# A change to a kernel

A Trainium2 kernel in raw Bass. Each change is traced through the code before it is run; then its result is given, and at the end why.

## The inputs

From the reference program:

~~~python
D_MODEL = 1024
BATCH = 1
SEQ = 256
DEPTH = 2
MEM_LEN = 256
EPS = 1e-6
N_EVEN = (DEPTH + 1) // 2
N_ODD = DEPTH // 2
MLSTM_HEADS = 4
MLSTM_DQK = 64
MLSTM_DV = 128
MLSTM_CHUNK = 64
GATE_SOFTCAP = 15.0
SB_HEADS = 4
SB_DH = 128
SB_BLOCK = 128
GDN_HEADS = 8
GDN_DK = 128
GDN_DV = 128
GDN_CONV = 4
GDN_CHUNK = 64
XA_HEADS = 4
XA_DH = D_MODEL // XA_HEADS
D_FF = 4 * D_MODEL
ML_QK = MLSTM_HEADS * MLSTM_DQK
ML_V = MLSTM_HEADS * MLSTM_DV
SB_W = SB_HEADS * SB_DH
AB_SIZES = (ML_QK, ML_QK, ML_V, ML_V, MLSTM_HEADS, MLSTM_HEADS, SB_W, SB_W, SB_W)
AB_IN = sum(AB_SIZES)
AB_OUT = ML_V + SB_W
GDN_QK = GDN_HEADS * GDN_DK
GDN_VW = GDN_HEADS * GDN_DV
GDN_CONV_CH = 2 * GDN_QK + GDN_VW
C_SIZES = (GDN_CONV_CH, GDN_VW, GDN_HEADS, GDN_HEADS)
C_IN = sum(C_SIZES)
HEAD_DIM = 64
ROPE_DIM = HEAD_DIM // 4
ROPE_THETA = 500000.0
N_FOX_HEADS = 8
N_DSA_HEADS = 8
N_MOBA_HEADS = D_MODEL // HEAD_DIM
DSA_KV_RANK = 128
DSA_NOPE_DIM = HEAD_DIM - ROPE_DIM
DSA_V_DIM = HEAD_DIM
def setup_inputs(seed=0):
    out = dict(first_inputs(seed))
    for name, value in second_inputs(seed + 1).items():
        if name != "x":
            out[name + "_2"] = value
    return out
def setup_inputs(seed=0):
    import zlib
    import numpy as np
    out = dict(_drawn_inputs(seed))
    spreads = {}
    factors = {'ab_b_i': 8.0,
     'ab_head_gain': 5.139,
     'c_head_gain': 6.787,
     'xa_norm': 8.0,
     'mem_norm': 8.0,
     'attn_norm_2': 5.035,
     'ffn_norm_2': 4.976,
     'final_norm_2': 2.839,
     'g_ckv_2': 8.0,
     'conv_b_2': 8.0}
    for name, (base, spread) in spreads.items():
        noise = np.random.default_rng([zlib.crc32(name.encode()), seed]).standard_normal(out[name].shape)
        drawn = base * np.exp(spread * noise) if base else spread * noise
        out[name] = jnp.asarray(drawn.astype(out[name].dtype))
    for name, factor in factors.items():
        out[name] = (out[name] * factor).astype(out[name].dtype)
    return out
~~~

## The kernel

This version passes the check below. Parts that the changes do not touch are left out, as marked.

~~~python
from contextlib import ExitStack
import numpy as np
import concourse.bass as bass
from concourse import mybir
F32 = mybir.dt.float32
F32R = mybir.dt.float32r
I32 = mybir.dt.int32
ACT = mybir.ActivationFunctionType
ALU = mybir.AluOpType
AX = mybir.AxisListType.X
P = 128
T = 256
TT = T // P
D = 1024
C = D // P
EPS = 1e-6
BIG = 1e30
TURN = (6.28125, 0.0019350051879882812, 3.0199159819656787e-07)
PI_IN = 3.1415925
PANEL = 8
RING = 6
LEAD = 3
BANKS = 4
ML_H, SB_H, GD_H, XA_H, FOX_H, DSA_H, IDX_H, MOBA_H = 4, 4, 8, 4, 8, 8, 4, 16
FF = 4096
FF2 = 2816
# ... lines 27 to 32 stand in the diff
        plan.append((name, k * m // (P * P * PANEL)))
    add("ab_in", D, 3 * D); add("xk0", D, D); add("ab_out", D, D)
    for l in range(2):
        if l:
            add("c_in", D, 4 * D); add("xk1", D, D); add("c_out", D, D)
        for n in ("xv", "xq", "xo"):
            add(f"{n}{l}", D, D)
        add(f"w1_{l}", D, FF); add(f"w2_{l}", FF, D)
    add("even_in", D, 22 * P); add("even_out", D, D)
    add("up0", D, 2 * FF2); add("down0", FF2, D)
    add("odd_in", D, 3 * D); add("odd_out", D, D)
    add("up1", D, 2 * FF2); add("down1", FF2, D)
    return plan
N_PANELS = sum(n for _, n in stream_plan())
FIRST = {}
for _name, _n in stream_plan():
    FIRST[_name] = FIRST.get("end", 0)
    FIRST["end"] = FIRST[_name] + _n
CONSTS = {}
def _const_columns():
    at = 0
    for name, n in (("inv_freq", 1), ("eps", 1), ("zero", 1), ("ones", T), ("ident", P),
# ... lines 55 to 57 left out
        CONSTS[name] = (at, n)
        at += n
    return at
N_CONST = _const_columns()
SMALLS = {}
def _small_columns():
    at = 0
    for name, n in (("mix_norm", 2 * C), ("xa_norm", 2 * C), ("mem_norm", C), ("mlp_norm", 2 * C), ("final_norm", C),
                    ("attn_norm_2", 2 * C), ("ffn_norm_2", 2 * C), ("final_norm_2", C), ("ab_head_gain", ML_H),
                    ("c_head_gain", 1), ("c_conv_w", 24 * 4), ("conv_w_2", 2 * FF2_C * 3), ("conv_b_2", 2 * FF2_C),
                    ("g_ckv_2", 1), ("ab_b_i", 1), ("ab_b_f", 1), ("c_a_log", 1), ("c_dt_bias", 1), ("b_fox_f_2", 1),
                    ("w_if", C * 8), ("w_ba", C * 16), ("w_fi", C * 12), ("w_uk_2", 4 * P), ("w_uv_2", DSA_H * 64)):
        SMALLS[name] = (at, n)
        at += n
    return at
N_SMALL = _small_columns()
class Counts:
    def __init__(self, eng, sems):
        self.eng, self.sems, self.seen = eng, sems, {}
    def expect(self, name, n=1):
        self.seen[name] = self.seen.get(name, 0) + n
        return self.seen[name]
    def more(self, name, n=1):
        self.eng.wait_ge(self.sems(name), self.expect(name, n))
def build_program(nc, panels, consts_in, smalls_in, x_in, mem_in, pos_in, out):
    with ExitStack() as ctx:
        def sb(name, shape, dt=F32):
            return ctx.enter_context(nc.sbuf_tensor(name, shape, dt))
        sems = {}
        def sem(name):
            if name not in sems:
                sems[name] = ctx.enter_context(nc.semaphore(name))
            return sems[name]
# ... lines 91 to 105 left out
        WORK = 17208
        work, work_r = sb_over("work", "work_parts", [P, WORK], F32, F32R)
        rstd = sb("rstd", [P, 2, 2 * T])
# ... lines 109 to 111 left out
        ps_act = ctx.enter_context(nc.psum_tensor("ps_act", [P, BANKS, 2 * T], F32))
        ps_dve = ctx.enter_context(nc.psum_tensor("ps_dve", [P, BANKS, 2 * T], F32))
        panel_here = [sem(f"panel_here{i}") for i in range(RING)]
        def const(name, rows=P):
            at, n = CONSTS[name]
            return consts[0:rows, at:at + n]
        def small(name, rows=P):
            at, n = SMALLS[name]
            return smalls[0:rows, at:at + n]
# ... lines 121 to 123 left out
        def area(at, *shape, of=None):
            n = int(np.prod(shape))
            assert at + n <= WORK, (at, shape)
            v = (of or work)[:, at:at + n]
            if len(shape) == 2:
                return v.rearrange("p (a b) -> p a b", b=shape[1])
            if len(shape) == 3:
                return v.rearrange("p (a b c) -> p a b c", b=shape[1], c=shape[2])
            return v
        def pair(ap):
            return ap.rearrange("p (a b) -> p a b", b=T)
        def plain(ap):
            return ap.bitcast(F32)
# ... lines 137 to 161 left out
        gd_cols = area(16384, 8, 8)
        gd_row = lambda i: mixT[0:GD_H, (4 + i) % C, :]
        qk_sq = [area(13312 + 512 * i, 2, T) for i in range(2)]
        conv_y = [sq[:, 2 * i:2 * i + 2, :] for i in range(4)]
        gd_gb = [scratch[:, 2 * i:2 * i + 2, :] for i in range(2)]
        gd_dec = [scratch[:, 4 + i, :].rearrange("p (c s) -> p c s", c=2) for i in range(2)]
        gd_eg = [scratch[:, 6, i * P:(i + 1) * P] for i in range(2)]
        gd_kc = [scratch[:, 7, i:i + 1] for i in range(2)]
        ev = area(0, 17, T)
        EV_IQ, EV_IK, EV_KR, EV_CKV, EV_DQ, EV_FQ, EV_FK = 0, 2, 3, 4, 5, 9, 13
        fv = area(4352, 2, 512)
        qlat = area(5376, 8, T)
        olat = area(7424, 8, T)
        ckv_n = area(9472, T)
        ckv_tok = area(9728, 2, P)
        ev_rows = area(9984, 4, T)
        dsa_mask = area(11008, 2, T)
        idx_acc = area(11520, 2, T)
        idx_r = [area(12032 + 512 * i, 2, T) for i in range(2)]
        iw = area(13056, 2, 4)
        top8 = area(13064, 2, 8)
        rope_tmp = sq[:, 2:4, :]
# ... lines 184 to 192 stand in the diff
        angle_i = sb("angle_i", [P, T], I32)
        angle = area(0, 4, T)
        block = ctx.enter_context(nc.Block())
        @block.sync
        def _(sp):
            first = CONSTS["ident"][0]
            sp.dma_start(xT[:, :, :], x_in).then_inc(sem("stream_here"), 16)
            sp.dma_start(consts[:, 0:first], consts_in[:, 0:first]).then_inc(sem("smalls_here"), 16)
            sp.dma_start(angle_i[:, :], pos_in.partition_broadcast(P)).then_inc(sem("smalls_here"), 16)
            sp.dma_start(smalls[:, :], smalls_in).then_inc(sem("smalls_here"), 16)
            for s in range(RING):
                if s == 3:
                    sp.dma_start(consts[:, first:], consts_in[:, first:]).then_inc(sem("consts_here"), 16)
                sp.dma_start(ring[:, s, :], panels[s]).then_inc(panel_here[s], 16)
            sp.dma_start(memn[:, :, :], mem_in).then_inc(sem("memory_here"), 16)
            rounds = N_PANELS // RING
            with sp.Fori(1, rounds) as r:
                for s in range(RING):
                    sp.wait_ge(sem("panels_used"), r * RING + (s + 1 - RING))
                    sp.dma_start(ring[:, s, :], panels[r * RING + s]).then_inc(panel_here[s], 16)
            for n in range(rounds * RING, N_PANELS):
                sp.wait_ge(sem("panels_used"), n + 1 - RING)
# ... lines 215 to 219 left out
        def _(pool):
            def low_part(s, n):
                pool.wait_ge(sem("hi_made"), n + 1)
                pool.tensor_tensor(ring_lo[:, s, :], ring[:, s, :], plain(ring_hi[:, s, :]),
                                   ALU.subtract).then_inc(sem("lo_made"), 1)
# ... lines 225 to 231 left out
        def _(pe):
            told = Counts(pe, sem)
            state = {"head": 0, "block": 0, "used": 0, "act": 0, "dve": 0}
            owner = {"act": [], "dve": []}
            def bank(who, freed_by):
                n = state[who]
                state[who] += 1
                if n >= BANKS:
                    name, value = owner[who][n - BANKS]
                    pe.wait_ge(sem(name), value)
                owner[who].append((freed_by, told.expect(freed_by)))
                return (ps_act if who == "act" else ps_dve)[:, n % BANKS, :]
# ... lines 244 to 246 left out
            def mark(ins, full):
                if full:
                    ins.then_inc(sem(f"{full}_full"), 1)
                elif state["used"]:
                    ins.then_inc(sem("panels_used"), 1)
                    state["used"] -= 1
            def flip(o, a, full=None):
                mark(pe.transpose(o, a, ident[0:a.shape[0], 0:a.shape[0]]), full)
            def weights():
                n, b = divmod(state["block"], PANEL)
                if b == 0:
                    pe.wait_ge(sem("lo_made"), n + 1)
                state["block"] += 1
                return n % RING, slice(b * P, (b + 1) * P), b == PANEL - 1
            def product(o, w, x, start, stop, full, used=0):
                mm(o, w[0], x[0], start, False)
                mm(o, w[0], x[1], False, False)
                state["used"] += used
                mm(o, w[1], x[0], False, stop, full)
            def project(who, freed_by, src, k_chunks, m_tiles, need=None, skip=(), then=None, after=None):
                for m0 in range(0, m_tiles, 2):
                    o = bank(who, freed_by)
                    for m in range(m0, m0 + 2):
                        for k in range(k_chunks):
                            if need and m == 0:
                                need(k)
                            s, cols, ends = weights()
                            if m in skip:
                                state["used"] += ends
                                continue
                            last = k == k_chunks - 1 and (m == m0 + 1 or m + 1 in skip)
                            product(o[:, (m - m0) * T:(m - m0 + 1) * T], (ring_hi[:, s, cols], ring_lo[:, s, cols]),
                                    (src[0][:, k, :], src[1][:, k, :]), k == 0, k == k_chunks - 1,
                                    who if last else None, ends)
                    if then and m0 == 0:
                        then()
                    if after:
                        after(m0 // 2)
            def project_tokens(who, freed_by, src, n_banks):
                for p in range(n_banks):
                    o = bank(who, freed_by)
                    n = state["block"] // PANEL
                    pe.wait_ge(sem("lo_made"), n + 2)
                    state["block"] += 2 * PANEL
                    s = n % RING
                    hi, lo = (r[:, s:s + 2, :].rearrange("p m (k c) -> p m k c", c=P) for r in (ring_hi, ring_lo))
                    for t in range(TT):
                        for k in range(C):
                            end = t == TT - 1 and k == C - 1
                            ts = slice(t * P, (t + 1) * P)
# ... lines 297 to 311 left out
            def pairs_of(name):
                def need(k):
                    if k % 2 == 0:
                        told.more(name)
                return need
            x_parts, mix_parts = (x_hi, x_lo), (mix_hi, mix_lo)
            def softmax_heads(heads, scores, values, causal=True, drained="mix_out"):
                at = {}
                for s in range(heads + 3):
                    if s < heads:
                        scores(s, bank("dve", "smax"))
                    if 2 <= s < heads + 2:
                        h = s - 2
                        o = bank("act", "act_out")
                        at[h] = told.seen["act_out"]
# ... lines 327 to 332 left out
                    if s >= 3:
                        h = s - 3
                        pe.wait_ge(sem("act_out"), at[h])
# ... lines 336 to 341 left out
                            if causal:
                                mm(o[rows, to + P:to + T], v(1), p[:, T:T + P], False, True, last)
                            else:
                                mm(o[rows, to:to + T], v(1), p[:, T:2 * T], False, True, last)
            def out_project():
                project("dve", "resid", mix_parts, C, 8, need=pairs_of("mix_parts"))
            def memory_keys(after=None):
                project("act", "mem_keys", x_parts, C, 8, need=pairs_of("mem_parts"), after=after)
            def xa():
                project_tokens("act", "mem_values", x_parts, 2)
                norm_sums(added=4)
                project_tokens("act", "mem_values", x_parts, 2)
                project("act", "act_out", x_parts, C, 8, need=pairs_of("normed"))
                pe.wait_ge(sem("act_out"), told.seen["act_out"])
                def scores(h, o):
                    for t in range(TT):
                        for c in range(2):
                            mm(o[:, t * T:(t + 1) * T], xq[:, 2 * h + c, t * P:(t + 1) * P], xk[:, 2 * h + c, :],
                               c == 0, c == 1, "dve" if t and c else None)
                def values(h):
                    return [(slice(0, P), c * T, lambda k, c=c: xv[:, k, h * T + c * P:h * T + (c + 1) * P])
                            for c in range(2)]
# ... lines 364 to 376 stand in the diff
            pe.wait_ge(sem("smalls_here"), 48)
            norm_sums()
            def gates_ab():
                o = bank("dve", "gate_sums")
                w_if = small("w_if").rearrange("p (k c) -> p k c", k=C)
                narrow(o[0:ML_H, 0:T], w_if, sq, 0, 4)
                narrow(o[0:ML_H, T:2 * T], w_if, sq, 4, 8, who="dve")
            project("act", "act_out", x_parts, C, 8, need=pairs_of("normed"), then=gates_ab)
            project_tokens("act", "act_out", x_parts, 2)
            def ml_rows(h):
                mm(bank("dve", "ml_d"), sel[0:ML_H, h, :], ab_rows[0:ML_H, 1:3, :], True, True, "dve")
            def ml_scores(h):
                o = bank("dve", "ml_p")
                r = slice(64 * (h % 2), 64 * (h % 2) + 64)
                for j in range(2):
                    mm(o[:, j * T:(j + 1) * T], ml_k[r, h // 2, j * P:(j + 1) * P], ml_q[r, h // 2, :],
                       True, True, "dve" if j else None)
            def ml_out(h):
                pe.wait_ge(sem("ml_p"), h + 1)
                o = bank("dve", "ml_h")
                for j in range(2):
                    mm(o[:, 0:T], ml_v[:, j, h * P:(h + 1) * P], ml_p[h % 2][:, j, :], j == 0, j == 1)
# ... lines 399 to 417 left out
            def mlstm_products(s):
                if s in (2, 3):
                    project_tokens("act", "act_out", x_parts, 1)
                else:
                    project("act", "act_out", x_parts, C, 2)
            sb_at = told.seen["act_out"]
# ... lines 424 to 437 left out
            pe.wait_ge(sem("act_out"), told.seen["act_out"])
# ... lines 439 to 455 left out
            project("dve", "resid", mix_parts, C, 8,
                    need=lambda k: told.more("mix_parts", 3 if k == 0 else 1) if k in (0, 2) else None)
# ... lines 458 to 465 left out
            def head_norm():
                told.more("squared")
                mm(bank("act", "rstd"), ones, qk_sq[state["head"] % 2], True, True, "act")
                state["head"] += 1
            project("dve", "conv", x_parts, C, 24, need=pairs_of("normed"), then=gates_c,
# ... lines 471 to 480 left out
            project("act", "gate", x_parts, C, 8, after=with_gates)
            told.more("qk", GD_H)
            for half in range(2):
                for s in range(HALF + 1):
# ... lines 485 to 487 left out
                    if s:
                        h = half * HALF + s - 1
                        o = bank("dve", "attn")
                        for c in range(2):
                            cs = slice(c * P, (c + 1) * P)
                            mm(o[:, c * T:(c + 1) * T], qkv4[:, 1, h, cs], qkv4[:, 0:2, h, cs], True, True,
# ... lines 494 to 502 left out
                for k in range(LEVELS):
                    y_at = {}
                    for g in range(2):
                        told.more("b_ready")
                        if k == 0:
# ... lines 508 to 510 left out
                            t_at[g] = told.seen["t_ready"]
                        else:
# ... lines 513 to 516 left out
                            y_at[g] = told.seen["y_ready"]
                    for g in range(2 if k else 0):
# ... lines 519 to 529 left out
                        t_at[g] = told.seen["t_ready"]
                pe.wait_ge(sem("t_ready"), told.seen["t_ready"])
                at = {}
                for hh in range(HALF):
# ... lines 534 to 536 left out
                    at[hh] = told.seen["act_out"]
                for hh in range(HALF):
                    pe.wait_ge(sem("act_out"), at[hh])
                    o = bank("act", "act_out")
                    mm(o[:, 0:P], gd_kd[:, 2 * hh, :], gd_y[:, 2 * hh, :], True, True, "act")
                    at[hh] = told.seen["act_out"]
                for hh in range(HALF):
                    pe.wait_ge(sem("act_out"), at[hh])
# ... lines 545 to 547 left out
                    at[hh] = told.seen["act_out"]
                for hh in range(HALF):
                    h = half * HALF + hh
                    pe.wait_ge(sem("act_out"), at[hh])
# ... lines 552 to 555 left out
                for g in range(2):
                    pe.wait_ge(sem("osq"), told.seen["osq"] - 2 + 2 * g)
# ... lines 558 to 573 left out
            project("act", "act_out", x_parts, C, 4, need=pairs_of("normed"), then=gates_even)
            rope_from = told.seen["act_out"]
            project("act", "act_out", x_parts, C, 2, skip=(1,))
            ckv_at = told.seen["act_out"]
# ... lines 578 to 582 left out
            project("act", "act_out", x_parts, C, 4)
            dq_at = told.seen["act_out"]
            pe.wait_ge(sem("roped"), told.seen["roped"])
            for t in range(TT):
                for i in range(2):
                    o = bank("act", "idx_relu")
                    r = slice(64 * i, 64 * i + 64)
# ... lines 590 to 596 left out
            project("act", "act_out", x_parts, C, 8)
            project_tokens("act", "act_out", x_parts, 2)
            rotate(ev[:, EV_DQ:EV_DQ + 2, :], dq_at)
            rotate(ev[:, EV_DQ + 2:EV_DQ + 4, :], dq_at)
            pe.wait_ge(sem("act_out"), told.seen["act_out"])
            told.more("gate_rows")
            def half_rows(h):
                return slice(64 * (h % 2), 64 * (h % 2) + 64)
# ... lines 605 to 613 left out
            pe.wait_ge(sem("roped"), told.seen["roped"])
# ... lines 615 to 623 left out
            pe.wait_ge(sem("act_out"), told.seen["act_out"])
# ... lines 625 to 631 left out
            softmax_heads(DSA_H, dsa_scores, lambda h: [(slice(0, P), 0, lambda k: ckv_tok[:, k, :])], drained="act_out")
            pe.wait_ge(sem("act_out"), told.seen["act_out"])
# ... lines 634 to 640 left out
            project("dve", "moba_qk", x_parts, C, 16, need=pairs_of("stream_parts"),
                    then=lambda: norm_sums(added=4))
            for n in range(8):
                rotate((mo_q if n < 4 else mo_k)[:, 2 * (n % 4):2 * (n % 4) + 2, :], n + 1, "moba_qk")
                if n % 2:
                    project_tokens("act", "act_out", x_parts, 1)
            pe.wait_ge(sem("roped"), told.seen["roped"])
# ... lines 648 to 659 left out
        def _(act):
            told = Counts(act, sem)
            state = {"n": 0, "norm": 0, "split": 0}
            said, last = {}, []
            def tell(ins, name):
                said[name] = said.get(name, 0) + 1
                ins.then_inc(sem(name), 1)
                last[:] = [name]
            def settle():
                if last:
                    act.wait_ge(sem(last[0]), said[last[0]])
            def step(ins):
                tell(ins, "act_step")
                settle()
            def reach(stage, i=0):
                while state["split"] <= min(FIRST[stage] + i + LEAD, N_PANELS - 1):
                    n = state["split"]
                    state["split"] += 1
                    act.wait_ge(panel_here[n % RING], 16 * (n // RING + 1))
                    tell(act.activation(ring_hi[:, n % RING, :], ring[:, n % RING, :], ACT.Copy), "hi_made")
            def take():
                n = state["n"]
                state["n"] += 1
                settle()
                act.wait_ge(sem("act_full"), n + 1)
                return ps_act[:, n % BANKS, :]
            def copy_out(dst, scale=1.0, name="act_out", cols=2 * T, func=ACT.Copy):
                src = take()[:, 0:cols]
# ... lines 688 to 690 left out
            def squares(stage, k, added=0):
                for c in range(0, C, 2):
                    reach(stage, -(-(c + 2) * k // PANEL) - 1)
                    told.more("resid")
                    tell(act.activation(sq[:, c:c + 2, :], xT[:, c:c + 2, :], ACT.Square),
# ... lines 696 to 698 left out
            def rsqrt(cols, mean):
                log_exp()
                o = take()
                r = rstd[:, state["norm"] % 2, 0:cols]
                state["norm"] += 1
                m = meansq[:, (state["norm"] - 1) % 2, 0:cols]
                step(act.activation(m, o[:, 0:cols], ACT.Identity, bias=eps, scale=mean))
                step(act.activation(r, m, ACT.Ln))
                tell(act.activation(r, r, ACT.Exp, scale=-0.5), "rstd")
            def softmax_heads(heads, causal, drain):
                pt_cols = T + P if causal else 2 * T
                for s in range(heads + 3):
                    if s < heads:
                        told.more("smax")
                        for t in range(2):
                            n = (t + 1) * P if causal else T
                            ins = act.activation(probs_sb[s % 3][:, t, 0:n], scores_sb[s % 3][:, t, 0:n], ACT.Exp,
                                                 bias=negmax[s % 3][:, t:t + 1], accum_out=rowsum[s % 3][:, t:t + 1])
# ... lines 717 to 721 left out
            def head_out(h):
                r = slice(64 * (h % 2), 64 * (h % 2) + 64)
                tell(act.activation(mixT[r, h // 2, :], take()[r, 0:T], ACT.Copy), "mix_out")
            def logs(dst, src):
                log_exp()
                step(act.activation(dst, src, ACT.Abs))
                step(act.activation(dst, dst, ACT.Exp, scale=-1.0))
                return act.activation(dst, dst, ACT.Ln, bias=1.0)
            def memory_keys(l, start, stop):
                for p in range(start, stop):
                    reach(f"xk{l}", 2 * p + 1)
                    copy_out(xk[:, 2 * p:2 * p + 2, :], name="mem_keys")
            def xa(l):
                for p in range(4):
                    reach(f"xv{l}", 2 * p + 1)
                    if p == 2:
                        rsqrt(T, 1.0 / D)
                    copy_out(xv[:, :, p * T:(p + 1) * T], name="mem_values")
                for p in range(4):
                    reach(f"xq{l}", 2 * p + 1)
                    copy_out(xq[:, 2 * p:2 * p + 2, :], scale=(D // XA_H) ** -0.5)
# ... lines 743 to 765 stand in the diff
            for c in range(0, C, 2):
                tell(act.activation(sq[:, c:c + 2, :], xT[:, c:c + 2, :], ACT.Square), "squared")
            reach("ab_in", -1)
            rsqrt(T, 1.0 / D)
            told.more("angles")
            act.activation(sinT[:, :], angle[:, 0, :], ACT.Sin)
            tell(act.activation(cosT[:, :], angle[:, 1, :], ACT.Sin), "tables")
            drains = [(sb_q[:, 2 * p:2 * p + 2, :], P ** -0.5) for p in range(2)]
            drains += [(sb_k[:, 2 * p:2 * p + 2, :], 1.0) for p in range(2)]
            drains += [(sb_v[:, :, p * T:(p + 1) * T], 1.0) for p in range(2)]
            for p, (dst, scale) in enumerate(drains):
                reach("ab_in", 2 * p + 1)
                copy_out(dst, scale=scale)
            reach("ab_in", 13)
            copy_out(ml_q)
            r = lambda i: ab_rows[0:ML_H, i, :]
            told.more("gate_sums")
            act.activation(r(3), r(3), ACT.Tanh, scale=1.0 / 15)
            tell(logs(r(5), r(4)), "gate_logs")
            act.wait_ge(sem("memory_here"), 16)
            for c in range(0, C, 2):
                tell(act.activation(sq[:, c:c + 2, :], memn[:, c:c + 2, :], ACT.Square), "squared")
# ... lines 788 to 792 left out
            for s in range(SB_H + 2):
# ... lines 794 to 798 left out
                if s < SB_H:
                    o = pair(take())
                    logs(sb_l[s % 2], o)
                    tell(act.activation(sb_z[s % 2], o, ACT.Copy), "sb_z")
# ... lines 803 to 809 left out
            settle()
# ... lines 811 to 813 left out
            for h in range(ML_H):
                told.more("ml_d")
                for j in range(2):
                    ins = act.activation(ml_w[h % 2][:, j, :], ml_d[h % 2][:, j, :], ACT.Exp,
                                         bias=ab_cols[:, 4 * j + h:4 * j + h + 1])
                tell(ins, "ml_w")
            reach("xk0", 0)
            for g in range(2):
                told.more("ml_h", 2)
                tell(act.activation(sq[:, 2 * g:2 * g + 2, :], hm[:, 2 * g:2 * g + 2, :], ACT.Square), "squared")
# ... lines 824 to 839 left out
            settle()
# ... lines 841 to 844 left out
            def head_squares(h):
                settle()
                tell(act.activation(qk_sq[h % 2], qkv4[:, 0:2, h, :], ACT.Square), "squared")
# ... lines 848 to 872 left out
            for half in range(2):
                for s in range(HALF + 1):
                    if s < HALF:
                        h = half * HALF + s
                        told.more("gb")
                        for c in range(2):
                            act.activation(gd_dec[h % 2][:, c, :], gd_dec[h % 2][:, c, :], ACT.Exp,
                                           bias=gd_cols[:, 4 + c, h:h + 1])
                        act.activation(gd_eg[h % 2], gd_gb[h % 2][:, 0, P:T], ACT.Exp)
                        settle()
                        tell(act.activation(gd_kc[h % 2], gd_cols[:, 0, h:h + 1], ACT.Exp, scale=-1.0,
                                       bias=gd_gb[h % 2][:, 0, P - 1:P]), "decays")
                    if s:
                        hh, h = s - 1, half * HALF + s - 1
                        act.wait_ge(sem("decays"), h + 1)
                        o = take()
                        for j, (dst, scale) in enumerate((
# ... lines 890 to 892 left out
                            ins = act.activation(dst, o[:, j * P:(j + 1) * P], ACT.Copy, scale=scale)
                        tell(ins, "act_out")
                if half == 0:
                    settle()
# ... lines 897 to 901 left out
                for hh in range(HALF):
                    o = take()
                    act.activation(gd_y[:, 2 * hh, :], o[:, 0:P], ACT.Copy)
                    tell(act.activation(gd_y[:, 2 * hh + 1, :], o[:, P:2 * P], ACT.Copy, scale=-1.0), "act_out")
# ... lines 906 to 908 left out
                for hh in range(HALF):
                    h = half * HALF + hh
                    o = take()
                    act.activation(qkv4[:, 2, h, :], o[:, 0:T], ACT.Copy)
                    tell(act.activation(sq[:, 4 + hh, :], o[:, 0:T], ACT.Square), "osq")
# ... lines 914 to 923 left out
            for c in range(0, C, 2):
                told.more("renewed", 2)
                tell(act.activation(sq[:, c:c + 2, :], xT[:, c:c + 2, :], ACT.Square), "squared")
# ... lines 927 to 936 left out
            o = take()
            act.activation(sq[:, 0, :], o[:, 0:T], ACT.Square)
            tell(act.activation(ev[:, EV_CKV, :], o[:, 0:T], ACT.Copy), "act_out")
# ... lines 940 to 971 left out
            for p in range(4):
                reach("odd_in", 2 * p + 17)
                o = pair(take())
                for t in range(TT):
                    ins = act.activation(mo_v[:, t, p * T:(p + 1) * T], o[:, t, :], ACT.Copy, scale=mo_norm[:, t:t + 1])
# ... lines 977 to 983 left out
        def _(dve):
            told = Counts(dve, sem)
            state = {"n": 0, "norm": 0}
            said, last = {}, []
            def tell(ins, name):
                said[name] = said.get(name, 0) + 1
                ins.then_inc(sem(name), 1)
                last[:] = [name]
            def settle():
                if last:
                    dve.wait_ge(sem(last[0]), said[last[0]])
            def step(ins):
                tell(ins, "dve_step")
                settle()
            def take():
                n = state["n"]
                state["n"] += 1
                settle()
                dve.wait_ge(sem("dve_full"), n + 1)
                return ps_dve[:, n % BANKS, :]
            def factors(cols):
                told.more("rstd")
                state["norm"] += 1
                n = (state["norm"] - 1) % 2
# ... lines 1008 to 1019 left out
            def in_parts(hi, lo, x, cs, name):
                settle()
                step(dve.tensor_copy(hi[:, cs, :], x[:, cs, :]))
                tell(dve.tensor_tensor(lo[:, cs, :], x[:, cs, :], plain(hi[:, cs, :]), ALU.subtract), name)
            def norm(gain, x_free=None):
                f = factors(T)
                def whole(c0):
# ... lines 1027 to 1029 left out
                    tell(ins, "dve_step")
# ... lines 1031 to 1034 left out
                for c in range(0, C, 2):
                    if not x_free:
                        whole(c)
                    in_parts(x_hi, x_lo, sq, slice(c, c + 2), "normed")
            def residual(gain=None, add=0):
                def add_squares(c):
                    told.more("to_add")
                    if c:
                        settle()
                        tell(dve.tensor_tensor(sq[:, 0:2, :], sq[:, 0:2, :], sq[:, c:c + 2, :], ALU.add),
                             "squares_added" if c == 2 * add - 2 else "dve_step")
                for c in range(0, C, 2):
                    if c >= 4 and c - 4 < 2 * add:
                        add_squares(c - 4)
                    o = pair(take())
                    tell(dve.tensor_tensor(xT[:, c:c + 2, :], xT[:, c:c + 2, :], o, ALU.add), "resid")
                    if gain is None:
                        continue
                    settle()
# ... lines 1054 to 1056 left out
                    for i in (c, c + 1):
                        ins = dve.scalar_tensor_tensor(x_lo[:, i, :], xT[:, i, :], gain[:, i:i + 1],
                                                       plain(x_hi[:, i, :]), ALU.mult, ALU.subtract)
                    tell(ins, "stream_parts")
                for c in range(C - 4, 2 * add, 2):
                    add_squares(c)
            def mix_parts(drained):
                for c in range(0, C, 2):
                    if drained[c // 2]:
                        told.more("mix_out", drained[c // 2])
                    in_parts(mix_hi, mix_lo, mixT, slice(c, c + 2), "mix_parts")
            def mix_half(p0):
                for c in (2 * p0, 2 * p0 + 2):
                    in_parts(mix_hi, mix_lo, mixT, slice(c, c + 2), "mix_parts")
            def mem_parts():
                for c in range(0, C, 2):
                    in_parts(x_hi, x_lo, memn, slice(c, c + 2), "mem_parts")
            def softmax_heads(heads, mask, causal=True):
                for s in range(heads + 1):
                    if s < heads:
                        o = take()
# ... lines 1078 to 1084 left out
                    if s:
                        h = s - 1
                        told.more("sexp")
                        step(dve.reciprocal(rowsum[h % 3][:, 2:4], rowsum[h % 3][:, 0:2]))
                        for t in range(2):
                            n = (t + 1) * P if causal else T
                            ins = dve.tensor_scalar(probs_sb[h % 3][:, t, 0:n], probs_sb[h % 3][:, t, 0:n],
                                                    rowsum[h % 3][:, 2 + t:3 + t], None, ALU.mult)
                        tell(ins, "pnorm")
            def rope(raw):
                o = pair(take())
                dve.tensor_tensor(rope_tmp, o, spread(sinT[:, :], 2), ALU.mult)
                step(dve.tensor_tensor(raw, raw, spread(cosT[:, :], 2), ALU.mult))
                tell(dve.tensor_tensor(raw, raw, rope_tmp, ALU.add), "roped")
            def causal_mask(name):
                return pair(const(name))
            xa_gain, mlp_gain, ffn_gain = small("xa_norm"), small("mlp_norm"), small("ffn_norm_2")
            zero = const("zero")
            def xa(l):
                norm(xa_gain[:, l * C:(l + 1) * C], ("mem_values", 4))
                softmax_heads(XA_H, pair(zero.broadcast_to((P, TT * T))), causal=False)
                mix_parts([1, 1, 1, 1])
# ... lines 1107 to 1143 stand in the diff
            dve.wait_ge(sem("smalls_here"), 48)
            a = lambda i: angle[:, i, :]
            step(dve.tensor_copy(a(0), angle_i[:, :]))
            step(dve.tensor_scalar(a(0), a(0), const("inv_freq"), None, ALU.mult))
            step(dve.tensor_scalar(a(1), a(0), 1.0 / (2 * np.pi), None, ALU.mult))
            step(dve.tensor_copy(angle_i[:, :], a(1)))
            step(dve.tensor_copy(a(1), angle_i[:, :]))
            for part in TURN:
                step(dve.scalar_tensor_tensor(a(0), a(1), -part, a(0), ALU.mult, ALU.add))
            for _ in range(2):
                step(dve.tensor_scalar(a(1), a(0), float(np.pi), -2 * np.pi, ALU.is_gt, ALU.mult))
                step(dve.tensor_tensor(a(0), a(0), a(1), ALU.add))
                step(dve.tensor_scalar(a(1), a(0), -float(np.pi), 2 * np.pi, ALU.is_lt, ALU.mult))
                step(dve.tensor_tensor(a(0), a(0), a(1), ALU.add))
            step(dve.tensor_scalar(a(1), a(0), float(np.pi / 2), None, ALU.add))
            step(dve.tensor_scalar(a(2), a(1), float(np.pi), -2 * np.pi, ALU.is_gt, ALU.mult))
            step(dve.tensor_tensor(a(1), a(1), a(2), ALU.add))
            step(dve.tensor_scalar(a(0), a(0), PI_IN, -PI_IN, ALU.min, ALU.max))
            tell(dve.tensor_scalar(a(1), a(1), PI_IN, -PI_IN, ALU.min, ALU.max), "angles")
            dve.wait_ge(sem("stream_here"), 16)
            norm(small("mix_norm")[:, 0:C])
            r = lambda i: ab_rows[0:ML_H, i, :]
            told.more("tables")
            o = take()
# ... lines 1168 to 1173 left out
            step(dve.scalar_tensor_tensor(r(0), r(3), 15.0, r(4), ALU.mult, ALU.subtract))
            step(dve.tensor_tensor_scan(r(1), one[0:ML_H, :], r(0), 0.0, ALU.mult, ALU.max))
            tell(dve.scalar_tensor_tensor(r(6), r(4), -1.0, r(1), ALU.mult, ALU.subtract), "gate_scans")
            dve.wait_ge(sem("consts_here"), 16)
            strict, strict01 = causal_mask("strict_t"), causal_mask("strict01_t")
            for s in range(SB_H + 1):
# ... lines 1180 to 1184 left out
                if s:
                    z = sb_z[(s - 1) % 2]
                    o = pair(take())
                    step(dve.tensor_tensor(z, z, o, ALU.subtract))
                    tell(dve.tensor_tensor(z, z, strict, ALU.add), "sb_arg")
            renorm(memn, small("mem_norm"), "memory_normed")
            tell(dve.tensor_copy(ab_cols[:, 0:8], take()[:, 0:8]), "cols")
            causal_t = causal_mask("causal_t")
            def ml_rows(h):
                o = take()
# ... lines 1195 to 1197 left out
            for s in range(ML_H + 1):
                if s + 1 < ML_H:
                    ml_rows(s + 1)
                if s < ML_H:
                    o = pair(take())
                    told.more("ml_w")
                    tell(dve.tensor_tensor(ml_p[s % 2], o, ml_w[s % 2], ALU.mult), "ml_p")
                    in_parts(x_hi, x_lo, memn, slice(2 * s, 2 * s + 2), "mem_parts")
                if s:
                    h = s - 1
                    o = take()
# ... lines 1209 to 1230 left out
            def conv(p):
                if p >= 4:
                    told.more("silu")
                o, y = pair(first if p == 0 else take()), conv_y[p % 4]
# ... lines 1235 to 1246 left out
            first, o = take(), take()
# ... lines 1248 to 1271 left out
            step(dve.tensor_copy(gd_cols[:, 0:4, :], take()[:, 0:32].rearrange("p (a b) -> p a b", b=8)))
# ... lines 1273 to 1277 left out
            def mix_heads(half):
                for g in range(2):
# ... lines 1280 to 1282 left out
                    step(dve.scalar_tensor_tensor(v, v, small("c_head_gain"), pair(f), ALU.mult, ALU.mult))
                    tell(dve.tensor_tensor(mixT[:, h:h + 2, :], v, gate[:, h:h + 2, :], ALU.mult), "mixed")
            for half in range(2):
                for s in range(HALF + 1):
                    if s < HALF:
                        h = half * HALF + s
                        o = take()
                        dve.tensor_copy(gd_gb[h % 2], pair(o))
                        tell(dve.tensor_tensor(gd_dec[h % 2], o[:, 0:T].rearrange("p (c s) -> p c s", c=2),
                                          spread(chunk_mask, 2), ALU.add), "gb")
                    if s:
                        h, hh = half * HALF + s - 1, s - 1
                        o = take().rearrange("p (c a b) -> p c a b", c=2, a=2)
                        told.more("decays")
                        js = slice(2 * hh, 2 * hh + 2)
# ... lines 1298 to 1303 left out
                def cut(k, g):
                    settle()
                    tell(dve.tensor_tensor(gd_b[:, 4 * g:4 * g + 4, :], gd_at[:, 4 * g:4 * g + 4, :],
                                      spread(levels[:, k, :], 4), ALU.mult), "b_ready")
                def renew(m, g):
                    o = take().rearrange("p (j b) -> p j b", b=P)
                    m = m[:, 4 * g:4 * g + 4, :]
                    tell(dve.tensor_tensor(m, m, o, ALU.subtract), "t_ready")
                for g in range(2):
                    cut(0, g)
                for g in range(2):
                    dve.wait_ge(sem("b_ready"), half * 2 * LEVELS + g + 1)
                    o = take().rearrange("p (j b) -> p j b", b=P)
                    gs = slice(4 * g, 4 * g + 4)
                    dve.tensor_tensor(gd_tt[:, gs, :], spread(ident, 4), gd_b[:, gs, :], ALU.subtract)
                    tell(dve.tensor_tensor(gd_t[:, gs, :], spread(ident, 4), o, ALU.subtract), "t_ready")
# ... lines 1320 to 1337 left out
            o = take()
# ... lines 1339 to 1380 left out
            for t in range(TT):
# ... lines 1382 to 1384 left out
                settle()
            for n in range(8):
                raw = (mo_q if n < 4 else mo_k)[:, 2 * (n % 4):2 * (n % 4) + 2, :]
                tell(dve.scalar_tensor_tensor(raw, pair(take()), 0.125 if n < 4 else 1.0, spread(f, 2), ALU.mult,
# ... lines 1389 to 1404 left out
def weight_stream(i):
    wi, e = i["ab_w_in"][0], i["w_in_even_2"][0]
    at = np.cumsum([0, 256, 256, 512, 512, 4, 4, 512, 512, 512])
    mq, mk, mv, mo, _, _, sq_, sk, sv = (wi[:, at[n]:at[n + 1]] for n in range(9))
    at = np.cumsum([0, 512, 512, 512, 8, 512, 128, 16, 256, 64, 4])
    fq, fk, fv, _, dq, ckv, kr, iq, ik, _ = (e[:, at[n]:at[n + 1]] for n in range(10))
    pad = np.zeros((D, 48), e.dtype)
    up = []
    for l in range(2):
        w = i["w_up_2"][l].reshape(D, 2, FF2_C, P).transpose(0, 2, 1, 3)
        up.append(w.reshape(D, 2 * FF2))
    out = {"ab_in": [sq_, sk, sv, mq, mk, mv, mo], "ab_out": [i["ab_w_out"][0]],
# ... lines 1417 to 1419 left out
           "up0": [up[0]], "up1": [up[1]], "down0": [i["w_down_2"][0]], "down1": [i["w_down_2"][1]]}
    for l in range(2):
        for n, name in (("xk", "xa_wk"), ("xv", "xa_wv"), ("xq", "xa_wq"), ("xo", "xa_wo")):
            out[f"{n}{l}"] = [i[name][l]]
        out[f"w1_{l}"], out[f"w2_{l}"] = [i["mlp_w1"][l]], [i["mlp_w2"][l]]
    parts = []
    for name, n in stream_plan():
        b = blocks_of(np.concatenate(out[name], axis=1))
        assert len(b) == n * PANEL, (name, len(b), n)
# ... lines 1429 to 1431 left out
def small_operands(i):
    s = np.zeros((P, N_SMALL), i["x"].dtype)
    def put(name, a):
        at, n = SMALLS[name]
        a = a.reshape(a.shape[0], -1)
        assert a.shape[1] == n, (name, a.shape)
        s[0:a.shape[0], at:at + n] = a
# ... lines 1439 to 1442 left out
    put("conv_w_2", i["conv_w_2"].reshape(2, 3, FF2_C, P).transpose(3, 0, 2, 1))
# ... lines 1444 to 1455 left out
def constants():
    c = np.zeros((P, N_CONST), np.float32)
    def put(name, a):
        at, n = CONSTS[name]
        c[0:a.shape[0], at:at + n] = a.reshape(a.shape[0], n)
# ... lines 1461 to 1510 left out
~~~

## The check

Each version is built for the chip and then run in the instruction-level simulator with its race detector on. The run must end, and the outputs must be finite and agree with the reference within bounds. A version can fail by a data race, a semaphore race, a deadlock, NaN or inf, wrong values, a read of memory that it has not written, or a refusal by the build. The simulator fills memory that was never written with NaN and refuses most reads of bytes that still belong to an earlier tile.

## Change 1, to the kernel above

~~~diff
--- before.py
+++ after.py
@@ -27,6 +27,7 @@
 FF2_C = FF2 // P
 TOPK = 64
 LEVELS = 7
+HIDDEN_FROM = {"w1_0": 2, "w1_1": 0, "up0": 1, "up1": 3}
 def stream_plan():
     plan = []
     def add(name, k, m):
@@ -184,9 +185,8 @@
         mo_q, mo_k, mo_v = area(0, 8, T), area(2048, 8, T), area(4096, 2, D)
         mo_diag, mo_norm = area(6144, P), area(6144 + P, TT)
         xq, xk, xv = area(0, 8, T), area(2048, 8, T), area(4096, TT, D)
-        h_hi, h_lo, hT = area(0, 32, T, of=work_r), area(8192, 32, T, of=work_r), area(8192, 32, T)
-        f_hi, f_lo, ffT = area(0, FF2_C, T, of=work_r), area(5632, FF2_C, T, of=work_r), area(5632, FF2_C, T)
-        ff_gu = [area(11264 + 512 * i, 2, T) for i in range(4)]
+        h_hi, h_lo = area(0, 32, T, of=work_r), area(8192, 32, T, of=work_r)
+        f_hi, f_lo = area(0, FF2_C, T, of=work_r), area(5632, FF2_C, T, of=work_r)
         ff_y = [area(13312 + 256 * i, T) for i in range(4)]
         ff_s = [area(14336 + 256 * i, T) for i in range(4)]
         sel = const("sel", 8).rearrange("p (h c) -> p h c", h=8)
@@ -364,13 +364,17 @@
                 softmax_heads(XA_H, scores, values, causal=False)
                 out_project()
             def mlp():
-                project("dve", "relu", x_parts, C, FF // P, need=pairs_of("stream_parts"),
+                project("dve", "hidden", x_parts, C, FF // P, need=pairs_of("stream_parts"),
                         then=lambda: norm_sums(added=4))
-                project("dve", "resid", (h_hi, h_lo), FF // P, C, need=pairs_of("hidden"))
+                at = told.seen["hidden"] - FF // P // 2
+                project("dve", "resid", (h_hi, h_lo), FF // P, C,
+                        need=lambda k: pe.wait_ge(sem("hidden"), at + k // 2 + 1) if k % 2 == 0 else None)
             def ffn():
-                project("dve", "gate_up", x_parts, C, 2 * FF2_C, need=pairs_of("stream_parts"),
+                project("dve", "ff_hidden", x_parts, C, 2 * FF2_C, need=pairs_of("stream_parts"),
                         then=lambda: norm_sums(added=4))
-                project("dve", "resid", (f_hi, f_lo), FF2_C, C, need=lambda k: told.more("ff_hidden"))
+                at = told.seen["ff_hidden"] - FF2_C
+                project("dve", "resid", (f_hi, f_lo), FF2_C, C,
+                        need=lambda k: pe.wait_ge(sem("ff_hidden"), at + k + 1))
             def rotate(raw, at, made="act_out"):
                 pe.wait_ge(sem(made), at)
                 mm(bank("dve", "roped"), rot, raw, True, True, "dve")
@@ -743,23 +747,33 @@
                 reach(f"xo{l}")
                 softmax_heads(XA_H, False, lambda h: copy_out(mixT[:, 2 * h:2 * h + 2, :], name="mix_out"))
                 squares(f"xo{l}", C, 4)
+            def hidden_bank():
+                n = state["hidden"]
+                state["hidden"] += 1
+                return ps_dve[:, n % BANKS, :]
             def mlp(l):
+                state["hidden"] = HIDDEN_FROM[f"w1_{l}"]
                 reach(f"w1_{l}", 1)
                 rsqrt(T, 1.0 / D)
                 for m in range(0, FF // P, 2):
                     reach(f"w1_{l}", m + 1)
+                    o = hidden_bank()
                     told.more("relu")
                     settle()
-                    step(act.activation(hT[:, m:m + 2, :], hT[:, m:m + 2, :], ACT.Square))
-                    tell(act.activation(h_hi[:, m:m + 2, :], hT[:, m:m + 2, :], ACT.Copy), "hidden_hi")
+                    step(act.activation(o, o, ACT.Square))
+                    tell(act.activation(h_hi[:, m:m + 2, :], pair(o), ACT.Copy), "hidden_hi")
                 squares(f"w2_{l}", FF // P, 3)
             def ffn(l):
+                state["hidden"] = HIDDEN_FROM[f"up{l}"]
                 reach(f"up{l}", 1)
                 rsqrt(T, 1.0 / D)
                 for m in range(FF2_C):
                     reach(f"up{l}", 2 * m + 1)
+                    u = hidden_bank()[:, T:2 * T]
                     told.more("taps")
                     tell(act.activation(ff_s[m % 4], ff_y[m % 4], ACT.Silu), "ff_silu")
+                    told.more("ff_gated")
+                    tell(act.activation(f_hi[:, m, :], u, ACT.Copy), "ff_hi")
                 squares(f"down{l}", FF2_C, 3 if l else 4)
             log_exp()
             act.wait_ge(sem("stream_here"), 16)
@@ -1107,37 +1121,33 @@
                 residual(mlp_gain[:, l * C:(l + 1) * C], add=4)
             def mlp(l):
                 f = spread(factors(T), 2)
-                for m in range(0, FF // P + 2, 2):
-                    if m < FF // P:
-                        o = pair(take())
-                        tell(dve.scalar_tensor_tensor(hT[:, m:m + 2, :], o, 0.0, f, ALU.max, ALU.mult), "relu")
-                    if m:
-                        cs = slice(m - 2, m)
-                        told.more("hidden_hi")
-                        tell(dve.tensor_tensor(h_lo[:, cs, :], hT[:, cs, :], plain(h_hi[:, cs, :]), ALU.subtract),
-                             "hidden")
+                assert state["n"] % BANKS == HIDDEN_FROM[f"w1_{l}"]
+                for m in range(0, FF // P, 2):
+                    o = pair(take())
+                    tell(dve.scalar_tensor_tensor(o, o, 0.0, f, ALU.max, ALU.mult), "relu")
+                    cs = slice(m, m + 2)
+                    told.more("hidden_hi")
+                    tell(dve.tensor_tensor(h_lo[:, cs, :], o, plain(h_hi[:, cs, :]), ALU.subtract), "hidden")
                 residual(add=3)
             def ffn(l, gain, add):
                 f = spread(factors(T), 2)
                 w = small("conv_w_2").rearrange("p (l m j) -> p l m j", l=2, j=3)[:, l]
                 bias = small("conv_b_2")[:, l * FF2_C:(l + 1) * FF2_C]
-                for m in range(FF2_C + 1):
-                    if m < FF2_C:
-                        gu, y = ff_gu[m % 4], ff_y[m % 4]
-                        o = pair(take())
-                        tell(dve.tensor_tensor(gu, o, f, ALU.mult), "gate_up")
-                        settle()
-                        g = gu[:, 0, :]
-                        step(dve.tensor_scalar(y, g, w[:, m, 2:3], bias[:, m:m + 1], ALU.mult, ALU.add))
-                        step(dve.scalar_tensor_tensor(y[:, 1:T], g[:, 0:T - 1], w[:, m, 1:2], y[:, 1:T],
-                                                      ALU.mult, ALU.add))
-                        tell(dve.scalar_tensor_tensor(y[:, 2:T], g[:, 0:T - 2], w[:, m, 0:1], y[:, 2:T],
-                                                      ALU.mult, ALU.add), "taps")
-                    if m:
-                        i = m - 1
-                        told.more("ff_silu")
-                        tell(dve.tensor_tensor(ffT[:, i, :], ff_gu[i % 4][:, 1, :], ff_s[i % 4], ALU.mult), "dve_step")
-                        in_parts(f_hi, f_lo, ffT, slice(i, i + 1), "ff_hidden")
+                assert state["n"] % BANKS == HIDDEN_FROM[f"up{l}"]
+                for m in range(FF2_C):
+                    y = ff_y[m % 4]
+                    o = pair(take())
+                    step(dve.tensor_tensor(o, o, f, ALU.mult))
+                    g, u = o[:, 0, :], o[:, 1, :]
+                    step(dve.tensor_scalar(y, g, w[:, m, 2:3], bias[:, m:m + 1], ALU.mult, ALU.add))
+                    step(dve.scalar_tensor_tensor(y[:, 1:T], g[:, 0:T - 1], w[:, m, 1:2], y[:, 1:T],
+                                                  ALU.mult, ALU.add))
+                    tell(dve.scalar_tensor_tensor(y[:, 2:T], g[:, 0:T - 2], w[:, m, 0:1], y[:, 2:T],
+                                                  ALU.mult, ALU.add), "taps")
+                    told.more("ff_silu")
+                    tell(dve.tensor_tensor(u, u, ff_s[m % 4], ALU.mult), "ff_gated")
+                    told.more("ff_hi")
+                    tell(dve.tensor_tensor(f_lo[:, m, :], u, plain(f_hi[:, m, :]), ALU.subtract), "ff_hidden")
                 residual(gain, add)
             def log_sigmoid(x, logs):
                 return dve.scalar_tensor_tensor(logs, x, 0.0, logs, ALU.min, ALU.subtract)
~~~

### Trace

1. Hunks, in order.
 - `HIDDEN_FROM` is a new table giving a first `ps_dve` bank for w1_0, w1_1, up0 and up1.
 - `hT`, `ffT` and `ff_gu` leave `work`; `h_hi/h_lo`, `f_hi/f_lo`, `ff_y` and `ff_s` keep their places.
 - PE: banks of the first projection are freed by "hidden" or "ff_hidden" instead of "relu" or "gate_up"; the second projection waits on explicit values.
 - ACT: `hidden_bank` indexes `ps_dve`. `mlp` squares in PSUM and copies to `h_hi`; `ffn` copies the up half to `f_hi`, with new semaphores "ff_gated" and "ff_hi".
 - DVE: relu, scaling and gating work in place in PSUM, without the one-step software pipeline; two asserts are added.

2. Are the PE counts right? In mlp, `project("dve", "hidden", x_parts, C, FF // P...)` takes 32/2 = 16 banks, and `bank` calls `told.expect(freed_by)` for each, so "hidden" rises by 16. DVE tells "hidden" once per `range(0, 32, 2)` trip: 16. `at = seen - 16`; the need at k=0 waits for at+1, at k=2 for at+2, at k=30 for at+16. Trip m writes `h_lo[:, m:m+2]`, so pair k//2 is the right one, and its increment follows the "hidden_hi" wait, covering `h_hi`. For layer 1, at = 16 and the waits are 17 to 32. In ffn there are 44/2 = 22 banks, 22 "ff_hidden" tells, and waits at+1 to at+22 for k = 0 to 21. The second projection's own banks raise "resid", not these names, so `at` is not disturbed.

3. Can PE refill a bank in use? Bank n waits for the freeing value of n-4. The mlp's fifth bank waits for its first "hidden". That is DVE's last read of `o`, `tell(dve.tensor_tensor(h_lo[:, cs, :], o, plain(h_hi...` , and it was issued after `told.more("hidden_hi")`, ACT's last access. In ffn "ff_hidden" follows `told.more("ff_hi")` likewise. The first four banks are held back by their older owners' values. After the mlp, the first resid banks wait for the last four hidden values. No bank is released early.

4. Do ACT and DVE meet in one PSUM bank? The PSUM page of the Trainium skill makes any two engines on the same bank and quadrant a collision, reads included. Mlp, m=0: DVE writes `o`, increments relu; ACT waits relu, squares with `step`, copies, increments hidden_hi; only then DVE reads. DVE's next instruction in between is the wait itself, so it is not in the bank. m=16 and m=30 have the same shape. Ffn: DVE scales `o`, runs three taps reading `g`, tells taps; ACT's `Silu` touches only SBUF. DVE waits ff_silu, writes `u`, tells ff_gated, waits ff_hi; ACT reads `u` between those two. No overlap.

5. Does ACT address the same bank as DVE? ACT's counter starts at `HIDDEN_FROM` and advances once per trip; DVE's starts at `state["n"]`, and the assert compares the two modulo 4. So a wrong table would be refused by the build, not race. Is the table right? Layer 0 before w1_0: gates 1, stick-breaking 4, cols 1, ml_d, ml_p and ml_h 12, resid 4, cross-attention scores 4, resid 4: 30, or 2 modulo 4, as written. The mlp takes 16+4 = 20, so 2 remains. Layer 1: conv 12 and one gate bank, one column bank, 16 head banks; the two-half level loops add counts that are partly left out. With those a multiple of 4, 14+16+8 brings 2 to 0, as written.

6. The remaining entries: w1_1 = 0, plus 20 is 0; the even layer must supply 1 modulo 4. Counted are 16 softmax banks, 4 resid, 1 gate bank, and rotations, some of them from calls in left-out lines. up0 = 1, plus 22+4 gives 3; the odd layer has 8 moba_qk, 8 roped, 16 heads, 4 resid = 36, so 3 again, as written. The sums agree; the takes in left-out lines cannot be confirmed.

7. Are the operands legal? The PSUM page allows one PSUM tensor input per VectorE instruction. `scalar_tensor_tensor(o, o, 0.0, f, ...)` pairs `o` with `f`; the old line used the same two inputs, and `factors` consumes "rstd", an SBUF tile. `h_lo` subtracts SBUF `h_hi`. The taps read `g` in PSUM, with `w` and `y` in SBUF. `u` meets `ff_s`; later it meets `f_hi`. Every output into PSUM is 4 bytes wide, satisfying the write rule. ACT squares a flat [P, 512] in place, one bank. `pair(o)` gives [P, 2, 256] for `h_hi[:, m:m+2, :]`. `hidden_bank()[:, T:2 * T]` is the half that DVE calls `o[:, 1, :]`.

8. Same-engine hazards: the Trainium skill's VectorE page says the drain does not make a read after write safe. In ffn `step` covers scaling and the first two taps. `u` was written by a stepped instruction, and the "ff_silu" wait implies taps completed. `f_lo` reads `u` after ff_hi, which follows ff_gated. `take` settles the last "ff_hidden". On ACT the square is a `step` before the copy. `settle()` before it covers the previous copy.

9. Buffer reuse over trips: `ff_y[m % 4]` is rewritten at m+4, after ff_silu of m was waited. ACT rewrites `ff_s[0]` at m=4, after waiting ff_gated of m=0, which is the reader. `f_hi` is now written by ACT instead of DVE: does an older reader of columns 0 to 5631 remain? ACT's write follows ff_gated, which follows dve_full of this projection; matmuls complete in program order, so older PE reads are over, and DVE's older work precedes by its settled waits. `h_hi` keeps its old writer, ACT.

10. Could the tighter handshake hang? Trip m of ACT first runs `reach(f"up{l}", 2 * m + 1)`, making panels up to 2m+4 with LEAD 3. One panel holds one m tile, so bank m needs 2m and 2m+1, already split. Panel 2m+4 loads once panel 2m-2 is used, which belongs to bank m-1; that bank needs only bank m-5 freed, done trips earlier. Mlp is alike with panels m and m+1. First trip: the rstd path needs norm_sums, issued after bank 0; ACT runs `rsqrt` before the loop, DVE `factors` before its loop. Last trip m=21: DVE waits ff_hi from ACT's same trip, then ACT goes on to `squares`. Every wait has an earlier producer.

11. New names: "ff_gated" is incremented by DVE only and "ff_hi" by ACT only, each once per trip. Removed "gate_up" was waited on by PE's bank frees, which moved, and by DVE's own `settle()` after the scaling, which is now a `step`. No remaining printed line uses `hT`, `ffT` or `ff_gu`.

12. Weighing: no fault was followed to a failure. Residual risk is a bank-start constant that left-out takes would contradict, giving a build refusal. The riskiest new access is ACT's square of a `ps_dve` bank in place; it is closed by the "relu" wait before it and by "hidden_hi" before DVE's reread. The forecast is that the version passes.

Verdict before the run: it passes the check (chance of passing: 87 in 100).

### Result

The version passed the check. It also gave the right result on a Trainium2 chip.

## Why change 1 passed

A near version failed with a data race:

~~~text
PsumBankConflict: PSUM bank conflict (core 0): Activation READ(ps_dve) and the earlier PE WRITE(ps_dve) both use PSUM bank 4, partitions 0-31, and nothing orders them: the earlier instruction is PE instruction #1781 and engine Activation is only synchronized with PE instructions through #1728.
Prior Instruction I-2149 :  PE Matmult out=[dt.float32@ps_dve_set:[[2048, 128], [1, 256]]] in=[dt.float32r@x_lo_set+256:[[2048, 128], [1, 256]], dt.float32r@ring_hi_set+2176:[[6144, 128], [1, 128]]] start_tensor_calc=False stop_tensor_calc=False tile_size=(128, 128) tile_position=(0, 0) 
[cut]
~~~

From that version to this one:

~~~diff
--- before.py
+++ after.py
@@ -28,5 +28,5 @@
 TOPK = 64
 LEVELS = 7
-HIDDEN_FROM = {"w1_0": 0, "w1_1": 0, "up0": 0, "up1": 0}
+HIDDEN_FROM = {"w1_0": 2, "w1_1": 0, "up0": 1, "up1": 3}
 def stream_plan():
     plan = []
@@ -1122,5 +1122,5 @@
             def mlp(l):
                 f = spread(factors(T), 2)
-                print("w1_", l, state["n"] % BANKS)
+                assert state["n"] % BANKS == HIDDEN_FROM[f"w1_{l}"]
                 for m in range(0, FF // P, 2):
                     o = pair(take())
@@ -1134,5 +1134,5 @@
                 w = small("conv_w_2").rearrange("p (l m j) -> p l m j", l=2, j=3)[:, l]
                 bias = small("conv_b_2")[:, l * FF2_C:(l + 1) * FF2_C]
-                print("up", l, state["n"] % BANKS)
+                assert state["n"] % BANKS == HIDDEN_FROM[f"up{l}"]
                 for m in range(FF2_C):
                     y = ff_y[m % 4]
~~~

The likeliest break is that ACT works on a `ps_dve` bank without `dve_full`. `hidden_bank` picks it from `HIDDEN_FROM`, so the "relu" or "ff_gated" wait protects only the bank DVE has just written. The indices must agree: `assert state["n"] % BANKS == HIDDEN_FROM[...]` makes the build compare them, and both then advance once per trip.

The takes that the trace counts before `w1_0` sum to 30, some of them from calls in left-out lines, and the assert that held confirms 2 as its first bank. The near version put 0 there and replaced the asserts with prints. Its ACT waited on "relu" for bank 2 and read bank 0. The message's bank 4 is `ps_dve` bank 0 if `ps_act` fills banks 0 to 3. The PE write starts at column 0 of `ps_dve` and reads `ring_hi_set+2176`, which is slot 2, block 1. `w1_0` begins at panel 64, so its third bank, banks 2, 3, 0 in turn, starts at panel 68, and 68 % 6 is 2. The pair is thus likely ACT's first square and PE's third bank.

With equal indices, "relu" then "hidden_hi", or "ff_gated" then "ff_hi", separate the engines, and "hidden" or "ff_hidden" frees the bank for PE. The deciding rule, from the PSUM page and applied in the message, is that two engines on one bank and quadrant must be ordered, reads included.

The trace in hindsight. The forecast was right. Step 5 decided it: it named the index agreement and the assert that enforces it; steps 3 and 4 supplied the waits. Step 5's 14+16+8 for layer 1 is four takes short: two residuals and the cross-attention scores make 12 after the heads, as in its own layer 0 count, and the remainder modulo 4 is the same. Recounted: 30 takes give 2 for `w1_0`; 20 more leave 2; 1 plus 26 gives 3 for `up1` before the odd layer, whose counted 36 keep it at 3. Steps 5 and 6 rested partly on left-out takes, and said so; the passing build settles that doubt, because all four asserts held.

To carry over. When one engine works in place in a PSUM bank that another engine's counter selects, check that both bank indices start equal and advance together, since a semaphore orders only what its producer had finished or waited for, not another engine's later work in a different bank.
